# A change to a kernel

A Trainium2 kernel in Tile for eight cores. Each change is traced through the code before it is run; then its result is given, and at the end why.

## The inputs

From the reference program:

~~~python
D_MODEL = 1024
BATCH = 1
SEQ = 1024
DEPTH = 1
D_MIX = D_MODEL
D_A = D_MIX // 2
D_B = D_MIX - D_A
HEADS_A = 4
HEAD_DIM_A = D_A // HEADS_A
HEADS_B = 8
CHUNK = 128
CONV_B_WIDTH = 31
D_FF = 2816
CONV_F_WIDTH = 3
D_IN = 2 * D_A + 2 * D_B
LN_EPS = 1e-5
DEEPNORM_ALPHA = (2.0 * DEPTH) ** 0.25
DEEPNORM_BETA = (8.0 * DEPTH) ** -0.25
kernel_name = "hybrid_sgu_conformer_convffn_deepnorm"
_first_inputs = setup_float32
_narrow_inputs = setup_float32
~~~

The reference program's inputs, by name, type and shape, before any split over the cores:

~~~text
x: bfloat16 [1, 1024, 1024]
w_in: bfloat16 [1024, 2048]
b_in: bfloat16 [2048]
ln_a_g: bfloat16 [4, 128]
ln_a_b: bfloat16 [4, 128]
w_spatial: bfloat16 [4, 128, 128]
b_spatial: bfloat16 [4, 128]
conv_b_w: bfloat16 [31, 512]
conv_b_b: bfloat16 [512]
ln_b_g: bfloat16 [512]
ln_b_b: bfloat16 [512]
w_out: bfloat16 [1024, 1024]
b_out: bfloat16 [1024]
ln1_g: bfloat16 [1024]
ln1_b: bfloat16 [1024]
w_up: bfloat16 [1024, 5632]
conv_f_w: bfloat16 [3, 5632]
conv_f_b: bfloat16 [5632]
w_down: bfloat16 [2816, 1024]
ln2_g: bfloat16 [1024]
ln2_b: bfloat16 [1024]
~~~

## The kernel

This version passes the check below. Lines that stand in the diff are not repeated here, as marked.

~~~python
import numpy as np
import ml_dtypes
import concourse.bass as bass
# ... lines 4 to 9 stand in the diff
ACTF = mybir.ActivationFunctionType
ALPHA = 2.0 ** 0.25
EPS = 1e-5
G8 = [list(range(8))]
DFF = 2816
FF = 352
FFB = [(0, 128), (128, 128), (256, 96)]
RT2 = 0.7071067811865476
SHARD8 = ("core_a", "core_b", "hbm")
def input_shard_spec():
    return {"w_down": (SHARD8, None), "x": (None, SHARD8, None)}
def _consts():
    bf = ml_dtypes.bfloat16
    eye = np.eye(128, dtype=np.float32)
    hi = np.float32(np.float32(ALPHA).astype(bf))
    lo = np.float32(np.float32(ALPHA - float(hi)).astype(bf))
    tri = np.triu(np.ones((128, 128), np.float32))
    sel = np.zeros((128, 2, 32), np.float32)
    comb = np.zeros((128, 128), np.float32)
    for p in range(128):
        for s in range(2):
            sel[p, s, 16 * s + p % 16] = 1.0
        comb[p, p % 32::32] = 0.25
    dm = np.tile(np.eye(32, dtype=np.float32), (4, 1))
    pm = np.zeros((128, 4, 36), np.float32)
# ... lines 35 to 43 stand in the diff
    def __getattr__(self, name):
        fn = getattr(self._eng, name)
        def call(*a, **k):
            ins = fn(*a, **k)
            self._tc.keep_in_program_order(ins)
            return ins
        return call
def kernel(tc, ins, outs):
    nc = tc.nc
    full = lambda h: h[tuple(slice(None) for _ in h.shape)]
    ins = {k: full(v) for k, v in ins.items()}
    outf = full(outs[0]).flatten_outer_dims()
    x = ins["x"].flatten_outer_dims()
# ... lines 57 to 63 stand in the diff
        PS = st.enter_context(tc.tile_pool(name="ps", bufs=8, space=bass.MemoryType.PSUM))
        def bank(dt=F32):
# ... lines 66 to 118 stand in the diff
        mhalf = sb([128, 4], F32, "mhalf")
        V.memset(mhalf[:], -0.5)
        yb = sb([128, 2, 264], BF, "yb")
        V.memset(yb[:, :, 0:8], 0.0)
        def dummy(n):
# ... lines 124 to 163 stand in the diff
                for i in range(4):
# ... lines 165 to 174 stand in the diff
                T.matmul(b[32 * i:32 * i + 32, g * 64:g * 64 + 36], tp[:, g * 32:(g + 1) * 32],
                         perm[:, i * 36:(i + 1) * 36], start=(g == 0), stop=True, skip_group_check=True,
                         tile_position=(0, 32 * i))
        Vt = sb([128, 2, 36], BF, "Vt")
        V.tensor_copy(Vt[:], b[:, 0:128].rearrange("p (g r) -> p g r", g=2)[:, :, 0:36])
        W = [sb([128, 36, 32], BF, f"W{g}") for g in range(2)]
# ... lines 181 to 260 stand in the diff
                     skip_group_check=True)
            for g in range(2):
                for e in range(9):
                    o0 = 128 * hh + 8 - e
                    T.matmul(pc[:, g * 128:(g + 1) * 128], yb[:, g, o0:o0 + 128],
                             W[g][:, 4 * e:4 * e + 4, :].rearrange("p j c -> p (j c)"),
                             start=False, stop=(e == 8), skip_group_check=True)
            A.copy(cs[hh][:].rearrange("q j (g c) -> q g j c", g=2),
# ... lines 269 to 319 stand in the diff
        rb = W2.tile([128, 1], F32, name="rb")
        V.bn_stats(s6[:], ybf)
        V.bn_aggr(mv[:], s6[:])
        V.tensor_scalar(rb[:], mv[:, 1:2], EPS, None, ALU.add)
        G.tensor_tensor(rb[:], rb[:], mhalf[:, 0:1], ALU.pow)
        cm = sb([128, 512], BF, "cm")
# ... lines 326 to 388 stand in the diff
            c = gv * 3 + b
# ... lines 390 to 398 stand in the diff
            c = gv * 3 + b
            h = hbig[hf][:, c, :]
            t1 = W2.tile([128, 512], BF, name="t1")
            V.scalar_tensor_tensor(t1[:n, :], h[:n, 1:513], fT[:n, c, 1:2], t[:n, :], ALU.mult, ALU.add)
            t2 = W2.tile([128, 512], BF, name=f"t2{gv}")
            V.scalar_tensor_tensor(t2[:n, :], h[:n, 0:512], fT[:n, c, 0:1], t1[:n, :], ALU.mult, ALU.add)
            return t2
        def silu(tg, b):
            n = FFB[b][1]
            s = W2.tile([128, 512], BF, name="sl")
            A.activation(s[:n, :], tg[:n, :], ACTF.Silu)
            return s
        def gate(s, tv, b, hf):
            n = FFB[b][1]
            rr = "p (r s t) -> p s r t"
            V.tensor_tensor(gT[hf][b][:n, :].rearrange("p (s r t) -> p s r t", s=4, r=8),
                            s[:n, :].rearrange(rr, r=8, s=4), tv[:n, :].rearrange(rr, r=8, s=4), ALU.mult)
        def down_mm(hf, s, bs, pp):
            for b in bs:
                o, n = FFB[b]
                for c in range(2):
                    T.matmul(pp[c][:], gT[hf][b][:n, s * 128:(s + 1) * 128], wd[b][:n, c * 512:(c + 1) * 512],
                             start=(b == 0), stop=(b == 2))
        def down_out(hf, s, pp, engs):
            sl = hf * 4 + s
            sd = W2.tile([128, 1024], BF, name="sd")
            for c in range(2):
                if engs[c] == "a":
                    A.mul(sd[:, c * 512:(c + 1) * 512], pp[c][:], 1.0 / ALPHA)
                else:
                    V.tensor_scalar(sd[:, c * 512:(c + 1) * 512], pp[c][:], 1.0 / ALPHA, None, ALU.mult)
            send(parts[sl][:], sd[:], S_PT + sl, rearrange="R (S t) c -> S (R t) c", sizes={"t": 16})
        def fin_res(r):
            hf, q = r // 2, r % 2
# ... lines 433 to 440 stand in the diff
            for s in range(2):
                for c in range(4):
# ... lines 443 to 456 stand in the diff
            V.tensor_scalar(m[:, 3:4], m[:, 2:3], -1.0, EPS / (ALPHA * ALPHA), ALU.mult, ALU.add)
            G.tensor_tensor(m[:, 3:4], m[:, 3:4], mhalf[:, 0:1], ALU.pow)
            o1 = W2.tile([128, 256], F32, name="o1")
# ... lines 460 to 476 stand in the diff
            if pend is not None:
                tg, tv, b, hf = pend
                gate(silu(tg, b), tv, b, hf)
                pend = None
        def block(b, hf, pss):
            nonlocal pend
            t0 = [evac(pss[gv], gv, b, hf) for gv in range(2)]
            t2 = [taps(t0[gv], gv, b, hf) for gv in range(2)]
            flush()
            pend = (t2[0], t2[1], b, hf)
        def up_h1(b):
            pss = [bank(), bank()]
            for gv in range(2):
                for k in range(8):
                    up_mm(pss[gv], gv, b, 1, k)
            return pss
        block(0, 0, [banks[0, 0], banks[1, 0]])
        block(1, 0, [banks[0, 1], banks[1, 1]])
        p0 = up_h1(0)
        block(2, 0, [banks[0, 2], banks[1, 2]])
        p1 = up_h1(1)
        block(0, 1, p0)
        p2 = up_h1(2)
        block(1, 1, p1)
        def down(hf, s, engs):
# ... lines 502 to 526 stand in the diff
~~~

## The check

Each version is built for the chip and then run in the instruction-level simulator with its race detector on. The run must end, and the outputs must be finite and agree with the reference within bounds. A version can fail by a data race, a semaphore race, a deadlock, NaN or inf, wrong values, a read of memory that it has not written, or a refusal by the build. The simulator fills memory that was never written with NaN and refuses most reads of bytes that still belong to an earlier tile. Tile gives a tile its slot at its first write; tiles of one tag take their slots in the order in which the code first writes them, while other ready work may be reordered; a deadlock over slots is found when the kernel is built. The race detector takes semaphore waits and drains, with what follows from them, as order. Queue order serves between TensorE's matmuls and transposes, except in the row-tile case below; on another engine it does not order a compute instruction's write after an earlier compute instruction's read, whatever the distance. It also counts as data races, when nothing orders them, two engines on one PSUM bank and 32-partition quadrant, reads included; two matmuls from different row tiles of one tiling mode into one bank and quadrant; and two Pool instructions in which different Q7 cores both read or both write the same 16 partitions, the cores being counted from each operand's start partition. A wait on an engine's compute instruction covers its earlier compute instructions. Most reads of SBUF or PSUM bytes last written under another tensor's name are refused, padding included.

## Change 1, to the kernel above

~~~diff
--- before.py
+++ after.py
@@ -4,6 +4,8 @@
 import concourse.tile as tile
 from contextlib import ExitStack
 from concourse import mybir
+from concourse.libnrt import PhysicalAddress, logical_to_physical_core_id
+from concourse.kernels.custom_comms.operand import get_peer_info
 BF = mybir.dt.bfloat16
 F32 = mybir.dt.float32
 ALU = mybir.AluOpType
@@ -35,9 +37,9 @@
     for i in range(4):
         for s in range(31):
             pm[s, i, 30 - s + i] = 1.0
-    rest = np.concatenate(
-        [hi * eye, lo * eye, tri, comb, sel.reshape(128, 64), dm, pm.reshape(128, 144)], axis=1)
-    return eye.astype(bf), rest.astype(bf)
+    early = np.concatenate([eye, dm, pm.reshape(128, 144)], axis=1)
+    rest = np.concatenate([hi * eye, lo * eye, tri, comb, sel.reshape(128, 64)], axis=1)
+    return early.astype(bf), rest.astype(bf)
 class _InOrder:
     def __init__(self, tc, eng):
         self._tc, self._eng = tc, eng
@@ -57,7 +59,7 @@
     eye_c, rest_c = _consts()
     eye_d = nc.inline_tensor(eye_c, name="eyed")
     rest_d = nc.inline_tensor(rest_c, name="restd")
-    T, V, A, G = (_InOrder(tc, e) for e in (nc.tensor, nc.vector, nc.scalar, nc.gpsimd))
+    T, V, A, G, S = (_InOrder(tc, e) for e in (nc.tensor, nc.vector, nc.scalar, nc.gpsimd, nc.sync))
     with ExitStack() as st:
         P = st.enter_context(tc.tile_pool(name="p", bufs=1))
         W2 = st.enter_context(tc.tile_pool(name="w2", bufs=3))
@@ -66,53 +68,48 @@
             return PS.tile([128, 512 if dt == F32 else 1024], dt, tag="b", name="bank")
         def sb(shape, dt=BF, name=None, tag=None):
             return P.tile(shape, dt, name=name, tag=tag or name)
-        xin = [sb([128, 2048], BF, f"xin{i}") for i in range(4)]
-        x1all = [sb([128, 8, 256], BF, f"x1all{i}") for i in range(4)]
+        xin = [sb([128, n], BF, f"xin{i}") for i, n in enumerate((2048, 2048, 2048, 1024, 1024))]
+        x1all = [sb([128, 8, n], BF, f"x1all{i}") for i, n in enumerate((128, 128, 256, 256, 256))]
         parts = [sb([128, 1024], BF, f"part{i}") for i in range(8)]
         gath = [sb([128, 8, 256], BF, f"gath{i}") for i in range(4)]
         rybt = sb([128, 8, 64], BF, "rybt")
         ryat = sb([128, 8, 64], BF, "ryat")
         xs = sb([128, 1024], BF, "xs")
-        nc.sync.dma_start(out=xs[:], in_=x[:, :])
-        ident = sb([128, 128], BF, "ident")
-        A.dma_start(out=ident[:], in_=eye_d[:, :])
+        S.dma_start(out=xs[:], in_=x[:, :])
+        early = sb([128, 304], BF, "early")
+        ident, dmask, perm = early[:, 0:128], early[:, 128:160], early[:31, 160:304]
+        A.dma_start(out=early[:], in_=eye_d[:, :])
         pid = nc.partition_id()
         hv = pid % 2
         head = pid // 2
         cc = st.enter_context(tc.collective(
             replica_groups=G8,
             shared_outs=[t[:] for t in xin + x1all + parts + gath + [rybt, ryat]],
-            sems=23))
+            sems=26))
         sems = list(cc.sems)
-        S_X, S_CB, S_YA, S_X1, S_PT, S_G = 0, 4, 6, 7, 11, 19
+        S_X, S_CB, S_YA, S_X1, S_PT, S_G = 0, 5, 7, 8, 13, 21
         def send(dst, src, sem, wait=None, **kw):
             inc = cc.remote_dma_broadcast_einops(dst, src, remote_sem=sems[sem], **kw)
             tc.keep_in_program_order(cc.last_trigger)
             cc.wait_inc(sems[sem], inc, acquire=[dst if wait is None else wait])
         w_in = ins["w_in"].rearrange("(k p) n -> p k n", p=128)
-        rest = sb([128, 752], BF, "rest")
-        ahi, alo, tri, comb = (rest[:, i * 128:(i + 1) * 128] for i in range(4))
-        sel = rest[:, 512:576]
-        dmask = rest[:, 576:608]
-        perm = rest[:31, 608:752]
         wzb = sb([128, 8, 2, 64], BF, "wzb")
         for ag in (1, 0):
-            nc.sync.dma_start(out=wzb[:, :, ag, :], in_=w_in[:, :, bass.ds(pid * 64 + 1024 + 512 * ag, 64)])
-        wuv = sb([128, 8, 2, 128], BF, "wuv")
-        for i in (1, 0):
-            nc.sync.dma_start(out=wuv[:, :, i, :], in_=w_in[:, :, bass.ds(head * 128 + 512 * i, 128)])
-        A.dma_start(out=rest[:], in_=rest_d[:, :])
+            S.dma_start(out=wzb[:, :, ag, :], in_=w_in[:, :, bass.ds(pid * 64 + 1024 + 512 * ag, 64)])
+        wv = [sb([128, 4, 128], BF, f"wv{i}") for i in range(2)]
+        for i in range(2):
+            S.dma_start(out=wv[i][:], in_=w_in[:, 4 * i:4 * i + 4, bass.ds(head * 128 + 512, 128)])
+        zz = sb([128, 512], BF, "zz")
+        V.memset(zz[:], 0.0)
         ones = sb([1, 512], BF, "ones")
         V.memset(ones[:], 1.0)
-        zz = sb([128, 512], BF, "zz")
-        V.memset(zz[:], 0.0)
         bi = ins["b_in"].rearrange("(q c) -> q c", c=512).rearrange("(o q) c -> o q c", o=1)
         bag = sb([1, 2, 64], BF, "bag")
         G.dma_start(out=bag[:], in_=bi[:, 2:4, bass.ds(pid * 64, 64)])
+        tp = sb([31, 64], BF, "tp")
+        G.dma_start(out=tp[:], in_=ins["conv_b_w"][:, bass.ds(pid * 64, 64)])
         buv = sb([1, 2, 128], BF, "buv")
         G.dma_start(out=buv[:], in_=bi[:, 0:2, bass.ds(head * 128, 128)])
-        tp = sb([31, 64], BF, "tp")
-        G.dma_start(out=tp[:], in_=ins["conv_b_w"][:, bass.ds(pid * 64, 64)])
         dsc = sb([1, 8], F32, "dsc")
         V.memset(dsc[:], 0.0)
         A.activation(dsc[:, 0:4], dsc[:, 4:8], ACTF.Sigmoid)
@@ -124,40 +121,20 @@
             d = bank()
             for _ in range(n):
                 T.matmul(d[:], zz[:, 0:128], zz[:], start=True, stop=True)
-        dummy(2)
-        b = bank(BF)
-        for k in range(8):
-            T.transpose(b[:, k * 128:(k + 1) * 128], xs[:, k * 128:(k + 1) * 128], ident[:])
-        xsT = [sb([128, 256], BF, f"xsT{i}") for i in range(4)]
-        for i in range(4):
+        dummy(4)
+        PC = [(0, 2), (2, 2), (4, 2), (6, 1), (7, 1)]
+        where = {k: (i, k - k0) for i, (k0, n) in enumerate(PC) for k in range(k0, k0 + n)}
+        for i, (k0, n) in enumerate(PC):
+            b = bank(BF)
+            for q in range(n):
+                T.transpose(b[:, q * 128:(q + 1) * 128], xs[:, (k0 + q) * 128:(k0 + q + 1) * 128], ident)
+            xsT = sb([128, n * 128], BF, f"xsT{i}")
             if i % 2 == 0:
-                V.tensor_copy(xsT[i][:], b[:, i * 256:(i + 1) * 256])
+                V.tensor_copy(xsT[:], b[:, 0:n * 128])
             else:
-                A.copy(xsT[i][:], b[:, i * 256:(i + 1) * 256])
-            send(xin[i][:].rearrange("p (r f) -> p r f", r=8), xsT[i][:], S_X + i, wait=xin[i][:],
+                A.copy(xsT[:], b[:, 0:n * 128])
+            send(xin[i][:].rearrange("p (r f) -> p r f", r=8), xsT[:], S_X + i, wait=xin[i][:],
                  repeat="R p f -> S p R f")
-        rcb = sb([1, 2, 4, 32], BF, "rcb")
-        src = ins["conv_b_b"].rearrange("(o c) -> o c", o=1)[:, bass.ds(pid * 64, 64)].rearrange("o (g c) -> o g c", g=2)
-        G.dma_start(out=rcb[:], in_=src.unsqueeze(2).broadcast_to([1, 2, 4, 32]))
-        wsn = sb([128, 128], BF, "wsn")
-        G.dma_start(out=wsn[:], in_=ins["w_spatial"][bass.ds(head, 1), :, :].rearrange("o t s -> t (o s)"))
-        gab = sb([128, 2, 128], BF, "gab")
-        for i, nm in enumerate(("ln_a_g", "ln_a_b")):
-            G.dma_start(out=gab[:, i, :], in_=ins[nm][bass.ds(head, 1), :].broadcast_to([128, 128]))
-        rbs = sb([1, 128], BF, "rbs")
-        G.dma_start(out=rbs[:], in_=ins["b_spatial"][bass.ds(head, 1), :])
-        gbb = sb([128, 512], BF, "gbb")
-        G.dma_start(out=gbb[:], in_=ins["ln_b_g"].partition_broadcast(128))
-        rlb = sb([1, 512], BF, "rlb")
-        G.dma_start(out=rlb[:], in_=ins["ln_b_b"].rearrange("(o c) -> o c", o=1))
-        rbo = sb([1, 1024], BF, "rbo")
-        G.dma_start(out=rbo[:], in_=ins["b_out"].rearrange("(o c) -> o c", o=1))
-        vr = sb([16, 128], BF, "vr")
-        G.dma_start(out=vr[0:8, :], in_=ins["ln1_g"].rearrange("(r c) -> r c", c=128))
-        G.dma_start(out=vr[8:16, :], in_=ins["ln1_b"].rearrange("(r c) -> r c", c=128))
-        fr = sb([4, 2, FF], BF, "fr")
-        G.dma_start(out=fr[0:3, :, :], in_=ins["conv_f_w"].rearrange("j (g c) -> j g c", g=2)[:, :, bass.ds(pid * FF, FF)])
-        G.dma_start(out=fr[3:4, :, :], in_=ins["conv_f_b"].rearrange("(o g c) -> o g c", o=1, g=2)[:, :, bass.ds(pid * FF, FF)])
         pg, pa, pv, pu = bank(), bank(), bank(), bank()
         for ag, ps in ((1, pg), (0, pa)):
             for grp in range(2):
@@ -165,10 +142,6 @@
                     T.matmul(ps[32 * i:32 * i + 32, grp * 256:(grp + 1) * 256], bag[:, ag, grp * 32:(grp + 1) * 32],
                              ones[:, 0:256], start=(grp == 0), stop=False, skip_group_check=True,
                              tile_position=(0, 32 * i))
-        for c in range(4):
-            T.matmul(pv[:, c * 128:(c + 1) * 128], ones[:, 0:128], buv[:, 1, :], start=(c == 0), stop=False,
-                     skip_group_check=True)
-        T.matmul(pu[:], buv[:, 0, :], ones[:], start=True, stop=False, skip_group_check=True)
         b = bank()
         for g in range(2):
             for i in range(4):
@@ -181,80 +154,103 @@
         for g in range(2):
             V.tensor_tensor(W[g][:], Vt[:, g, :].unsqueeze(2).broadcast_to([128, 36, 32]),
                             dmask.unsqueeze(1).broadcast_to([128, 36, 32]), ALU.mult)
+        for c in range(4):
+            T.matmul(pv[:, c * 128:(c + 1) * 128], ones[:, 0:128], buv[:, 1, :], start=(c == 0), stop=False,
+                     skip_group_check=True)
+        T.matmul(pu[:], buv[:, 0, :], ones[:], start=True, stop=False, skip_group_check=True)
         dummy(6)
+        def blk(k):
+            i, q = where[k]
+            return xin[i], q * 128, PC[i][1] * 128
         def mm_zb(k):
-            xt = xin[k // 2][:].rearrange("p (r f) -> p r f", r=8)
+            t, o, w = blk(k)
+            xt = t[:].rearrange("p (r f) -> p r f", r=8)
             for ag, ps in ((1, pg), (0, pa)):
                 for grp in range(2):
                     for i in range(4):
                         T.matmul(ps[32 * i:32 * i + 32, grp * 256:(grp + 1) * 256],
-                                 wzb[:, k, ag, grp * 32:(grp + 1) * 32],
-                                 xt[:, :, (k % 2) * 128 + i:(k % 2) * 128 + 128:4],
+                                 wzb[:, k, ag, grp * 32:(grp + 1) * 32], xt[:, :, o + i:o + 128:4],
                                  start=False, stop=(k == 7), skip_group_check=True, tile_position=(0, 32 * i))
         def mm_v(k):
+            t, o, w = blk(k)
             for c in range(4):
-                T.matmul(pv[:, c * 128:(c + 1) * 128],
-                         xin[k // 2][:, bass.ds(hv * 1024 + (c * 256 + (k % 2) * 128), 128)], wuv[:, k, 1, :],
-                         start=False, stop=(k == 7), skip_group_check=True)
+                T.matmul(pv[:, c * 128:(c + 1) * 128], t[:, bass.ds(hv * (4 * w) + (c * w + o), 128)],
+                         wv[k // 4][:, k % 4, :], start=False, stop=(k == 7), skip_group_check=True)
         def mm_u(k):
-            xt = xin[k // 2][:].rearrange("p (r f) -> p r f", r=8)
-            T.matmul(pu[:], wuv[:, k, 0, :], xt[:, bass.ds(hv * 4, 4), (k % 2) * 128:(k % 2) * 128 + 128],
+            t, o, w = blk(k)
+            xt = t[:].rearrange("p (r f) -> p r f", r=8)
+            T.matmul(pu[:], wu[:, k, :], xt[:, bass.ds(hv * 4, 4), o:o + 128],
                      start=False, stop=(k == 7), skip_group_check=True)
         for k in range(6):
             mm_zb(k)
             mm_v(k)
-        for k in (6, 7):
-            mm_zb(k)
-        for k in (6, 7):
-            mm_v(k)
-        xoT = sb([128, 8, 128], BF, "xoT")
-        for i in range(4):
-            for h in range(2):
-                for kk in range(2):
-                    G.tensor_copy(xoT[:, 2 * i + kk, 64 * h:64 * h + 64],
-                                  xin[i][:, bass.ds(head * 256 + hv * 64 + (h * 1024 + kk * 128), 64)])
+        mm_zb(6)
+        mm_zb(7)
+        mm_v(6)
+        mm_v(7)
         w_out = ins["w_out"].rearrange("(k p) n -> p k n", p=128)
         wo = [sb([128, 4, 1024], BF, f"wo{i}") for i in range(2)]
         w_up = ins["w_up"].rearrange("(k p) n -> p k n", p=128)
         wup = [sb([128, 8, FF], BF, f"wup{i}") for i in range(2)]
         wd = [sb([128, 1024], BF, f"wd{i}") for i in range(3)]
-        V.tensor_copy(wo[0][0:1, 0, 0:1], xin[3][0:1, 0:1])
+        wu = sb([128, 8, 128], BF, "wu")
+        V.tensor_copy(wu[0:1, 0, 0:1], xin[4][0:1, 0:1])
+        S.dma_start(out=wu[:], in_=w_in[:, :, bass.ds(head * 128, 128)])
+        wsn = sb([128, 128], BF, "wsn")
+        S.dma_start(out=wsn[:], in_=ins["w_spatial"][bass.ds(head, 1), :, :].rearrange("o t s -> t (o s)"))
+        rest = sb([128, 576], BF, "rest")
+        ahi, alo, tri, comb = (rest[:, i * 128:(i + 1) * 128] for i in range(4))
+        sel = rest[:, 512:576]
+        S.dma_start(out=rest[:], in_=rest_d[:, :])
         for i in range(2):
-            nc.sync.dma_start(out=wo[i][:], in_=w_out[:, 4 * i:4 * i + 4, :])
-        for i in range(2):
-            nc.sync.dma_start(out=wup[i][:], in_=w_up[:, :, bass.ds(pid * FF + i * DFF, FF)])
+            for h in range(2):
+                S.dma_start(out=wo[i][:, 2 * h:2 * h + 2, :], in_=w_out[:, 4 * i + 2 * h:4 * i + 2 * h + 2, :])
+        for h in range(2):
+            for i in range(2):
+                S.dma_start(out=wup[i][:, 4 * h:4 * h + 4, :], in_=w_up[:, 4 * h:4 * h + 4, bass.ds(pid * FF + i * DFF, FF)])
         for i, (o, n) in enumerate(FFB):
-            nc.sync.dma_start(out=wd[i][:n, :], in_=ins["w_down"][o:o + n, :])
+            S.dma_start(out=wd[i][:n, :], in_=ins["w_down"][o:o + n, :])
         g2b = sb([128, 2, 256], BF, "g2b")
         for i, nm in enumerate(("ln2_g", "ln2_b")):
             for c in range(4):
-                nc.sync.dma_start(out=g2b[32 * c:32 * c + 32, i, :], in_=ins[nm][256 * c:256 * c + 256].partition_broadcast(32))
-        for k in range(8):
-            mm_u(k)
-        sg = sb([128, 512], F32, "sg")
-        A.activation(sg[:], pg[:], ACTF.Sigmoid)
-        for g in range(2):
-            V.tensor_tensor(yb[:, g, 8:264], pa[:, g * 256:(g + 1) * 256], sg[:, g * 256:(g + 1) * 256], ALU.mult)
+                S.dma_start(out=g2b[32 * c:32 * c + 32, i, :], in_=ins[nm][256 * c:256 * c + 256].partition_broadcast(32))
+        rcb = sb([1, 2, 4, 32], BF, "rcb")
+        src = ins["conv_b_b"].rearrange("(o c) -> o c", o=1)[:, bass.ds(pid * 64, 64)].rearrange("o (g c) -> o g c", g=2)
+        G.dma_start(out=rcb[:], in_=src.unsqueeze(2).broadcast_to([1, 2, 4, 32]))
+        gab = sb([128, 2, 128], BF, "gab")
+        for i, nm in enumerate(("ln_a_g", "ln_a_b")):
+            G.dma_start(out=gab[:, i, :], in_=ins[nm][bass.ds(head, 1), :].broadcast_to([128, 128]))
+        rbs = sb([1, 128], BF, "rbs")
+        G.dma_start(out=rbs[:], in_=ins["b_spatial"][bass.ds(head, 1), :])
+        rbo = sb([1, 1024], BF, "rbo")
+        G.dma_start(out=rbo[:], in_=ins["b_out"].rearrange("(o c) -> o c", o=1))
+        gbb = sb([128, 512], BF, "gbb")
+        G.dma_start(out=gbb[:], in_=ins["ln_b_g"].partition_broadcast(128))
+        rlb = sb([1, 512], BF, "rlb")
+        G.dma_start(out=rlb[:], in_=ins["ln_b_b"].rearrange("(o c) -> o c", o=1))
+        xoT = sb([128, 8, 128], BF, "xoT")
+        vr = sb([16, 128], BF, "vr")
+        fr = sb([4, 2, FF], BF, "fr")
+        def pool_late():
+            for k in range(8):
+                t, o, w = blk(k)
+                for h in range(2):
+                    G.tensor_copy(xoT[:, k, 64 * h:64 * h + 64],
+                                  t[:, bass.ds(head * w + hv * 64 + (h * 4 * w + o), 64)])
+            G.dma_start(out=vr[0:8, :], in_=ins["ln1_g"].rearrange("(r c) -> r c", c=128))
+            G.dma_start(out=vr[8:16, :], in_=ins["ln1_b"].rearrange("(r c) -> r c", c=128))
+            G.dma_start(out=fr[0:3, :, :], in_=ins["conv_f_w"].rearrange("j (g c) -> j g c", g=2)[:, :, bass.ds(pid * FF, FF)])
+            G.dma_start(out=fr[3:4, :, :], in_=ins["conv_f_b"].rearrange("(o g c) -> o g c", o=1, g=2)[:, :, bass.ds(pid * FF, FF)])
+        dummy(4)
+        sg = sb([128, 2, 256], F32, "sg")
+        cs = [sb([128, 4, 64], BF, f"cs{hh}") for hh in range(2)]
+        pg3, pa3 = (p[:].rearrange("p (g m) -> p g m", g=2) for p in (pg, pa))
+        for hh in range(2):
+            ms = slice(128 * hh, 128 * hh + 128)
+            A.activation(sg[:, :, ms], pg3[:, :, ms], ACTF.Sigmoid)
+            V.tensor_tensor(yb[:, :, 8 + 128 * hh:136 + 128 * hh], pa3[:, :, ms], sg[:, :, ms], ALU.mult)
         ev = sb([128, 512], F32, "ev")
         A.activation(ev[:], pv[:], ACTF.Erf, scale=RT2)
-        eu = sb([128, 512], F32, "eu")
-        A.activation(eu[:], pu[:], ACTF.Erf, scale=RT2)
-        A.activation(dsc[:, 0:4], dsc[:, 4:8], ACTF.Silu)
-        vg = sb([128, 4, 128], F32, "vg")
-        V.scalar_tensor_tensor(vg[:].rearrange("p h d -> p (h d)"), ev[:], 1.0, pv[:], ALU.add, ALU.mult)
-        s6 = sb([128, 4, 6], F32, "s6a")
-        mva = sb([128, 4, 2], F32, "mva")
-        for c in range(4):
-            V.bn_stats(s6[:, c, :], vg[:, c, :])
-        for c in range(4):
-            V.bn_aggr(mva[:, c, :], s6[:, c, :])
-        ra = sb([128, 4], F32, "ra")
-        V.tensor_scalar(ra[:], mva[:, :, 1], 4 * EPS, None, ALU.add)
-        G.tensor_tensor(ra[:], ra[:], mhalf[:], ALU.pow)
-        vm = sb([128, 4, 128], BF, "vm")
-        for c in range(4):
-            V.scalar_tensor_tensor(vm[:, c, :], vg[:, c, :], mva[:, c, 0:1], gab[:, 0, :], ALU.subtract, ALU.mult)
-        cs = [sb([128, 4, 64], BF, f"cs{hh}") for hh in range(2)]
         for hh in range(2):
             pc = bank()
             T.matmul(pc[:, 0:256], ones[:, 0:128], rcb[:].rearrange("o g j c -> o (g j c)"), start=True, stop=False,
@@ -269,51 +265,46 @@
                    pc[:, 0:256].rearrange("q (g j c) -> q g j c", g=2, j=4))
             send(rybt[64 * hh:64 * hh + 64, :, :], cs[hh][:], S_CB + hh,
                  rearrange="R (S m) j c -> S (m j) R c", sizes={"m": 16})
+        vg = sb([128, 4, 128], F32, "vg")
+        V.scalar_tensor_tensor(vg[:].rearrange("p h d -> p (h d)"), ev[:], 1.0, pv[:], ALU.add, ALU.mult)
+        s6 = sb([128, 4, 6], F32, "s6a")
+        mva = sb([128, 4, 2], F32, "mva")
+        for c in range(4):
+            V.bn_stats(s6[:, c, :], vg[:, c, :])
+        for c in range(4):
+            V.bn_aggr(mva[:, c, :], s6[:, c, :])
+        ra = sb([128, 4], F32, "ra")
+        V.tensor_scalar(ra[:], mva[:, :, 1], 4 * EPS, None, ALU.add)
+        G.tensor_tensor(ra[:], ra[:], mhalf[:], ALU.pow)
+        pool_late()
+        vm = sb([128, 4, 128], BF, "vm")
+        for c in range(4):
+            V.scalar_tensor_tensor(vm[:, c, :], vg[:, c, :], mva[:, c, 0:1], gab[:, 0, :], ALU.subtract, ALU.mult)
         wsT = sb([128, 128], BF, "wsT")
         b = bank(BF)
-        T.transpose(b[:, 0:128], wsn[:], ident[:])
+        T.transpose(b[:, 0:128], wsn[:], ident)
         V.tensor_tensor(wsT[:], b[:, 0:128], tri, ALU.mult)
+        for k in range(8):
+            mm_u(k)
+        eu = sb([128, 512], F32, "eu")
+        A.activation(eu[:], pu[:], ACTF.Erf, scale=RT2)
+        A.activation(dsc[:, 0:4], dsc[:, 4:8], ACTF.Silu)
         psv = bank()
         psv3 = psv[:].rearrange("p (c t) -> p c t", c=4)
         T.matmul(psv3, ones[:, 0:128], rbs[:].unsqueeze(1).broadcast_to([1, 4, 128]), start=True, stop=False,
                  skip_group_check=True)
         T.matmul(psv3, gab[:, 1, :], wsT[:].unsqueeze(1).broadcast_to([128, 4, 128]), start=False, stop=False,
                  skip_group_check=True)
-        u2 = sb([128, 512], BF, "u2")
-        V.scalar_tensor_tensor(u2[:], eu[:], 1.0, pu[:], ALU.add, ALU.mult)
         wsr = sb([128, 4, 128], BF, "wsr")
         for c in range(4):
             V.tensor_scalar(wsr[:, c, :], wsT[:], ra[:, c:c + 1], None, ALU.mult)
             T.matmul(psv[:, c * 128:(c + 1) * 128], vm[:, c, :], wsr[:, c, :], start=False, stop=True,
                      skip_group_check=True)
+        u2 = sb([128, 512], BF, "u2")
+        V.scalar_tensor_tensor(u2[:], eu[:], 1.0, pu[:], ALU.add, ALU.mult)
         ya = sb([128, 512], BF, "ya")
         V.scalar_tensor_tensor(ya[:], u2[:], 0.5, psv[:], ALU.mult, ALU.mult)
         send(ryat[:], ya[:], S_YA, rearrange="R p (S t) -> S p R t", sizes={"t": 64})
-        po = [bank(), bank()]
-        for hf in range(2):
-            T.matmul(po[hf][:], ones[:, 0:128], rbo[:, hf * 512:(hf + 1) * 512], start=True, stop=False,
-                     skip_group_check=True)
-            for q in range(4):
-                k = hf * 4 + q
-                for a in (ahi, alo):
-                    T.matmul(po[hf][:, q * 128:(q + 1) * 128], xoT[:, k, :], a,
-                             start=False, stop=False, skip_group_check=True)
-        b = bank(BF)
-        T.transpose(b[:, 0:16], vr[:], ident[:16, :16])
-        vT = sb([128, 16], F32, "vT")
-        V.tensor_copy(vT[:], b[:, 0:16])
-        fT = sb([128, 6, 4], F32, "fT")
-        b = bank(BF)
-        for gv in range(2):
-            for q, (o, n) in enumerate(FFB):
-                i = gv * 3 + q
-                T.transpose(b[:n, i * 4:i * 4 + 4], fr[:, gv, o:o + n], ident[:4, :4])
-        for n, sl in ((96, slice(0, 6)), ):
-            V.tensor_copy(fT[:n, sl, :], b[:n, 0:24].rearrange("p (i j) -> p i j", j=4))
-        for i in (0, 3):
-            V.tensor_copy(fT[96:128, i:i + 2, :], b[96:128, i * 4:i * 4 + 8].rearrange("p (i j) -> p i j", j=4))
-        cbf = sb([128, 128], F32, "cbf")
-        G.tensor_copy(cbf[:], comb)
         ybf = rybt[:].rearrange("p r c -> p (r c)")
         s6 = W2.tile([128, 6], F32, name="s6b")
         mv = W2.tile([128, 2], F32, name="mvb")
@@ -326,63 +317,101 @@
         V.scalar_tensor_tensor(cm[:], ybf, mv[:, 0:1], gbb[:], ALU.subtract, ALU.mult)
         cn = sb([128, 512], BF, "cn")
         V.tensor_scalar(cn[:], cm[:], rb[:], None, ALU.mult)
+        po = [bank(), bank()]
+        for hf in range(2):
+            T.matmul(po[hf][:], ones[:, 0:128], rbo[:, hf * 512:(hf + 1) * 512], start=True, stop=False,
+                     skip_group_check=True)
+            for q in range(4):
+                k = hf * 4 + q
+                for a in (ahi, alo):
+                    T.matmul(po[hf][:, q * 128:(q + 1) * 128], xoT[:, k, :], a,
+                             start=False, stop=False, skip_group_check=True)
         pb = bank()
         for bk in range(4):
             T.matmul(pb[:, bk * 128:(bk + 1) * 128], rlb[:, bk * 128:(bk + 1) * 128], ones[:, 0:128],
                      start=(bk == 0), stop=False, skip_group_check=True)
         yaT = ryat[:].rearrange("p (h f) t -> p h (f t)", h=4)
-        for k in range(4):
+        def mm_ya(k):
             for hf in range(2):
                 T.matmul(po[hf][:], yaT[:, k, :], wo[0][:, k, hf * 512:(hf + 1) * 512], start=False, stop=False,
                          skip_group_check=True)
-        dummy(4)
+        mm_ya(0)
+        mm_ya(1)
         for bk in range(4):
-            T.matmul(pb[:, bk * 128:(bk + 1) * 128], cn[:, bk * 128:(bk + 1) * 128], ident[:], start=False, stop=True,
+            T.matmul(pb[:, bk * 128:(bk + 1) * 128], cn[:, bk * 128:(bk + 1) * 128], ident, start=False, stop=True,
                      skip_group_check=True)
         yT = sb([128, 512], BF, "yT")
         A.activation(yT[:], pb[:], ACTF.Silu)
-        dummy(2)
-        for hf in range(2):
+        mm_ya(2)
+        mm_ya(3)
+        quarters = [(0, 0, 512), (1, 0, 256), (1, 256, 512)]
+        for hf, c0, c1 in quarters:
             for k in range(4):
-                T.matmul(po[hf][:], yT[:, k * 128:(k + 1) * 128], wo[1][:, k, hf * 512:(hf + 1) * 512],
+                T.matmul(po[hf][:, c0:c1], yT[:, k * 128:(k + 1) * 128], wo[1][:, k, hf * 512 + c0:hf * 512 + c1],
                          start=False, stop=(k == 3), skip_group_check=True)
-        s12 = W2.tile([128, 2, 6], F32, name="s12")
-        for hf in range(2):
-            V.bn_stats(s12[:, hf, :], po[hf][:])
+        b = bank(BF)
+        T.transpose(b[:, 0:16], vr[:], ident[:16, :16])
+        vT = sb([128, 16], F32, "vT")
+        fT = sb([128, 6, 4], F32, "fT")
+        b2 = bank(BF)
+        for gv in range(2):
+            for q, (o, n) in enumerate(FFB):
+                i = gv * 3 + q
+                T.transpose(b2[:n, i * 4:i * 4 + 4], fr[:, gv, o:o + n], ident[:4, :4])
+        s12 = W2.tile([128, 3, 6], F32, name="s12")
+        V.tensor_copy(vT[:], b[:, 0:16])
+        for i, (hf, c0, c1) in enumerate(quarters):
+            V.bn_stats(s12[:, i, :], po[hf][:, c0:c1])
         mv = W2.tile([128, 2], F32, name="mv1")
         r1 = W2.tile([128, 1], F32, name="r1")
         nb = W2.tile([128, 1], F32, name="nb")
         V.bn_aggr(mv[:], s12[:].rearrange("p a b -> p (a b)"))
         V.tensor_scalar(r1[:], mv[:, 1:2], EPS, None, ALU.add)
         G.tensor_tensor(r1[:], r1[:], mhalf[:, 0:1], ALU.pow)
+        V.tensor_copy(fT[:96, :, :], b2[:96, 0:24].rearrange("p (i j) -> p i j", j=4))
         V.scalar_tensor_tensor(nb[:], mv[:, 0:1], -1.0, r1[:], ALU.mult, ALU.mult)
         xn = sb([128, 1024], BF, "xn")
-        dummy(5)
-        for i in range(4):
-            src = po[i // 2][:, (i % 2) * 256:(i % 2) * 256 + 256]
+        dummy(4)
+        X1P = [(0, 1), (1, 1), (2, 2), (4, 2), (6, 2)]
+        x1s = [sb([128, n * 128], BF, f"x1s{i}") for i, (k0, n) in enumerate(X1P)]
+        x1w = {k: (i, (k - k0) * 128) for i, (k0, n) in enumerate(X1P) for k in range(k0, k0 + n)}
+        def norm(i, c0, c1):
+            src = po[c0 // 512][:, c0 % 512:(c1 - 1) % 512 + 1]
             if i % 2 == 1:
-                A.activation(xn[:, i * 256:(i + 1) * 256], src, ACTF.Identity, bias=nb[:], scale=r1[:])
+                A.activation(xn[:, c0:c1], src, ACTF.Identity, bias=nb[:], scale=r1[:])
             else:
-                V.tensor_scalar(xn[:, i * 256:(i + 1) * 256], src, mv[:, 0:1], r1[:], ALU.subtract, ALU.mult)
-        x1s = [sb([128, 256], BF, f"x1s{i}") for i in range(4)]
-        for i in range(4):
+                V.tensor_scalar(xn[:, c0:c1], src, mv[:, 0:1], r1[:], ALU.subtract, ALU.mult)
+        norm(0, 0, 128)
+        norm(1, 128, 256)
+        norm(2, 256, 512)
+        norm(3, 512, 768)
+        norm(4, 768, 1024)
+        for i, (k0, n) in enumerate(X1P):
             b = bank(BF)
-            for q in range(2):
-                k = 2 * i + q
-                T.transpose(b[:, q * 128:(q + 1) * 128], xn[:, k * 128:(k + 1) * 128], ident[:])
-            V.tensor_scalar(x1s[i][:, 0:128], b[:, 0:128], vT[:, 2 * i:2 * i + 1],
-                            vT[:, 8 + 2 * i:9 + 2 * i], ALU.mult, ALU.add)
-            A.activation(x1s[i][:, 128:256], b[:, 128:256], ACTF.Identity,
-                         bias=vT[:, 9 + 2 * i:10 + 2 * i], scale=vT[:, 1 + 2 * i:2 + 2 * i])
+            for q in range(n):
+                k = k0 + q
+                T.transpose(b[:, q * 128:(q + 1) * 128], xn[:, k * 128:(k + 1) * 128], ident)
+            for q in range(n):
+                k = k0 + q
+                cl = slice(q * 128, (q + 1) * 128)
+                if k % 2 == 0:
+                    V.tensor_scalar(x1s[i][:, cl], b[:, cl], vT[:, k:k + 1], vT[:, 8 + k:9 + k], ALU.mult, ALU.add)
+                else:
+                    A.activation(x1s[i][:, cl], b[:, cl], ACTF.Identity, bias=vT[:, 8 + k:9 + k], scale=vT[:, k:k + 1])
             send(x1all[i][:], x1s[i][:], S_X1 + i, repeat="R p f -> S p R f")
-        gTb = sb([128, 6, 512], BF, "gTb", "xin0")
+        for i in (0, 3):
+            V.tensor_copy(fT[96:128, i:i + 2, :], b2[96:128, i * 4:i * 4 + 8].rearrange("p (i j) -> p i j", j=4))
+        cbf = sb([128, 128], F32, "cbf")
+        G.tensor_copy(cbf[:], comb)
+        dummy(8)
+        gTb = sb([128, 6, 512], BF, "gTb")
         gT = [[gTb[:, h * 3 + b, :] for b in range(3)] for h in range(2)]
         hbig = [sb([128, 6, 514], BF, f"hbig{i}") for i in range(2)]
         V.memset(hbig[0][:, :, 0:2], 0.0)
         def up_mm(ps, gv, b, hf, k):
             o, n = FFB[b]
-            T.matmul(ps[:n, :], wup[gv][:, k, o:o + n],
-                     x1all[k // 2][:, :, (k % 2) * 128 + hf * 64:(k % 2) * 128 + hf * 64 + 64],
+            i, c = x1w[k]
+            T.matmul(ps[:n, :], wup[gv][:, k, o:o + n], x1all[i][:, :, c + hf * 64:c + hf * 64 + 64],
                      start=(k == 0), stop=(k == 7))
         def evac(ps, gv, b, hf):
             n = FFB[b][1]
@@ -390,9 +419,9 @@
             h = hbig[hf][:, c, :]
             A.copy(h[:n, 2:514], ps[:n, :])
             t = W2.tile([128, 512], BF, name=f"t0{gv}")
-            A.activation(t[:n, :], ps[:n, :], ACTF.Identity, bias=fT[:n, c, 3:4], scale=fT[:n, c, 2:3])
+            G.tensor_scalar(t[:n, :], h[:n, 2:514], fT[:n, c, 2:3], fT[:n, c, 3:4], ALU.mult, ALU.add)
             if hf == 1:
-                G.tensor_copy(h[:n, 0:2], hbig[0][:n, c, 512:514])
+                A.copy(h[:n, 0:2], hbig[0][:n, c, 512:514])
             return t
         def taps(t, gv, b, hf):
             n = FFB[b][1]
@@ -433,8 +462,9 @@
             pf = bank()
             for kk in range(2):
                 for c in range(4):
-                    o = kk * 128 + hf * 64 + 32 * q
-                    T.matmul(pf[32 * c:32 * c + 32, kk * 128:(kk + 1) * 128], x1s[c][:, o:o + 32], ident[:],
+                    i, o = x1w[2 * c + kk]
+                    o += hf * 64 + 32 * q
+                    T.matmul(pf[32 * c:32 * c + 32, kk * 128:(kk + 1) * 128], x1s[i][:, o:o + 32], ident,
                              start=(kk == 0), stop=False, skip_group_check=True, tile_position=(0, 32 * c))
             return pf
         def fin_sum(r, pf):
@@ -443,14 +473,18 @@
                     T.matmul(pf[32 * c:32 * c + 32, 0:256], sel[:, 32 * s:32 * s + 32],
                              parts[2 * r + s][:, 256 * c:256 * c + 256],
                              start=False, stop=(s == 1), skip_group_check=True, tile_position=(0, 32 * c))
-        def fin_ln(r, pf):
+        def fin_stats(r, pf):
             s6 = W2.tile([128, 6], F32, name="s6f")
             mv = W2.tile([128, 2], F32, name="mvf")
             V.bn_stats(s6[:], pf[:, 0:256])
             V.bn_aggr(mv[:], s6[:])
             V.scalar_tensor_tensor(mv[:, 1:2], mv[:, 0:1], mv[:, 0:1], mv[:, 1:2], ALU.mult, ALU.add)
+            return mv
+        def fin_comb(mv):
             ps = bank()
             T.matmul(ps[:, 0:2], cbf[:], mv[:], start=True, stop=True)
+            return ps
+        def fin_norm(r, pf, ps):
             m = W2.tile([128, 4], F32, name="mf")
             V.tensor_copy(m[:, 0:2], ps[:, 0:2])
             V.scalar_tensor_tensor(m[:, 2:3], m[:, 0:1], m[:, 0:1], m[:, 1:2], ALU.mult, ALU.subtract)
@@ -460,17 +494,34 @@
             V.scalar_tensor_tensor(o1[:], pf[:, 0:256], m[:, 0:1], g2b[:, 0, :], ALU.subtract, ALU.mult)
             o = W2.tile([128, 256], BF, name="o")
             V.scalar_tensor_tensor(o[:], o1[:], m[:, 3:4], g2b[:, 1, :], ALU.mult, ALU.add)
-            send(gath[r][:], o[:], S_G + r, repeat="R p c -> S p R c")
+            return o
+        def store(r):
             hf, q = r // 2, r % 2
             dst = outf[hf * 512:(hf + 1) * 512, :].rearrange("(n q r) (c f) -> q c r n f", n=8, q=2, c=4)
             for c in range(4):
-                nc.sync.dma_start(out=dst[q, c], in_=gath[r][32 * c:32 * c + 32, :, :])
+                S.dma_start(out=dst[q, c], in_=gath[r][32 * c:32 * c + 32, :, :])
+        def gather(r, o):
+            send(gath[r][:], o[:], S_G + r, repeat="R p c -> S p R c")
+            store(r)
+        def gather_p2p(r, o):
+            for arm in tc.SwitchCoreId([mybir.EngineType.Pool], n=128):
+                me = arm.logical % 8
+                to = PhysicalAddress.from_phys(logical_to_physical_core_id(arm.logical - me, 0), node_id=arm.node_id_4)
+                mask = get_peer_info(arm.pa, to).peer_dma_mask
+                cc.remote_dma(gath[r][:, me, :], o[:], remote_sem=sems[S_G + r], pid=to.pnc, routing_id=to.rid,
+                              dma_engine_mask=mask)
+                if me == 0:
+                    n = 0
+                    for p in range(8):
+                        pp = PhysicalAddress.from_phys(logical_to_physical_core_id(arm.logical + p, 0), node_id=arm.node_id_4)
+                        n += bin(get_peer_info(pp, to).peer_dma_mask).count("1")
+                    cc.wait_inc(sems[S_G + r], n, acquire=[gath[r][:]])
+            store(r)
         banks = {(gv, b): bank() for b in range(3) for gv in range(2)}
-        for i in range(4):
+        for k in range(8):
             for b in range(3):
                 for gv in range(2):
-                    for q in range(2):
-                        up_mm(banks[gv, b], gv, b, 0, 2 * i + q)
+                    up_mm(banks[gv, b], gv, b, 0, k)
         pend = None
         def flush():
             nonlocal pend
@@ -502,25 +553,38 @@
             pp = [bank(), bank()]
             down_mm(hf, s, range(3), pp)
             down_out(hf, s, pp, engs)
+        block(2, 1, p2)
         down(0, 0, "aa")
-        block(2, 1, p2)
+        flush()
         down(0, 1, "aa")
-        flush()
-        down(0, 2, "av")
-        down(0, 3, "av")
+        down(0, 2, "aa")
+        down(0, 3, "aa")
+        pp0, pp1 = [bank(), bank()], [bank(), bank()]
+        down_mm(1, 0, (0, 1), pp0)
+        down_mm(1, 1, (0, 1), pp1)
+        down_mm(1, 0, (2,), pp0)
+        down_out(1, 0, pp0, "aa")
+        down_mm(1, 1, (2,), pp1)
+        down_out(1, 1, pp1, "aa")
         f0 = fin_res(0)
         fin_sum(0, f0)
-        down(1, 0, "av")
-        fin_ln(0, f0)
-        down(1, 1, "av")
+        m0 = fin_stats(0, f0)
         f1 = fin_res(1)
         fin_sum(1, f1)
-        down(1, 2, "av")
-        fin_ln(1, f1)
+        m1 = fin_stats(1, f1)
+        down(1, 2, "aa")
+        c0 = fin_comb(m0)
+        gather(0, fin_norm(0, f0, c0))
+        c1 = fin_comb(m1)
+        gather(1, fin_norm(1, f1, c1))
         down(1, 3, "av")
         f2 = fin_res(2)
         f3 = fin_res(3)
         fin_sum(2, f2)
-        fin_ln(2, f2)
+        m2 = fin_stats(2, f2)
+        c2 = fin_comb(m2)
+        gather_p2p(2, fin_norm(2, f2, c2))
         fin_sum(3, f3)
-        fin_ln(3, f3)
+        m3 = fin_stats(3, f3)
+        c3 = fin_comb(m3)
+        gather_p2p(3, fin_norm(3, f3, c3))
~~~

### Trace

1. Hunks in order.
- Two imports. The constants regroup: `early` is eye, dm, pm and `rest` is five blocks. `S` wraps nc.sync.
- xin becomes five pieces (2,2,2,1,1 blocks), x1all five pieces (1,1,2,2,2), and sems goes from 23 to 26.
- wuv splits into `wv[2]` and `wu`. Input DMAs move. xsT gets its own bank per piece.
- The bias matmuls for pv/pu move. mm_zb, mm_v and mm_u index through `blk`. wu, wsn and rest load later on S, and xoT, vr and fr move into `pool_late`.
- The sigmoid is halved, conv comes before LN-a, and mm_u, psv and u2 reorder.
- po, pb and the quarters reorder. bn_stats runs in three pieces, and norm and x1s in five. gTb gets its own tag.
- evac's second output moves to Pool, and the halo copy moves to ScalarE.
- fin_ln splits into stats, comb and norm. `gather_p2p` replaces the broadcast for r = 2 and 3. The tail is rescheduled.

2. Semaphores. S_X 0 covers 0..4, S_CB 5 covers 5..6, S_YA is 7, S_X1 8 covers 8..12, S_PT 13 covers 13..20 and S_G 21 covers 21..24. The last index is 24 and 26 are allocated, so no two streams share a slot and one is spare.

3. Constants. early is 128 + 32 + 144 = 304 columns, matching `sb([128, 304])`. ident is 0:128, dmask 128:160 and perm 160:304 on 31 rows. rest is 4*128 + 64 = 576. ident is now an access pattern, and its uses drop `[:]` or slice `[:16, :16]`. Widths and names agree.

4. x blocks. where[0] = (0,0), where[5] = (2,1), where[6] = (3,0) and where[7] = (4,0). For k = 5, w = 256 and o = 128. mm_v with hv = 1, c = 3 starts at 1024 + 768 + 128 = 1920 and ends at 2048, the piece's width. For k = 7, w = 128, the start is 512 + 384 = 896 and the end 1024. The xoT copy for k = 7, head 3, hv 1, h 1 starts at 384 + 64 + 512 = 960 and ends at 1024. All lie inside.

5. Does any late load come after its first reader? `wv[k // 4][:, k % 4, :]` is loaded before mm_v. wu is seeded by `V.tensor_copy(wu[0:1, 0, 0:1], xin[4][0:1, 0:1])`, then loaded by S, then read in mm_u. The seed and the DMA overlap, and Tile orders that pair. `pool_late()` is called before the po matmuls that read xoT and before the vr/fr transposes. cbf is written before fin_comb. Every reader has an earlier writer in program order.

6. PSUM slots, eight. Early live tiles are pg, pa, pv, pu plus the perm bank or a dummy. pg and pa free after yb, and pv after vg. Around pb the live tiles are po (2) and pb, with psv and pu ended by ya. Then b and b2 join po, plus the x1 transposes. At the up stage six banks are taken once po and b2 can drain, because their readers sit earlier on V and A. In the tail pp0, pp1 make four; then f0, f1 with pp make four; then c0, c1; then f2, f3. No release is behind a TensorE write that needs it.

7. PSUM sharing between engines. norm(0) on V and norm(1) on A both read po[0], and even/odd x1s readers share b. Could these collide? The Trainium skill's PSUM page says readers of one bank and quadrant collide as well, but Tile serialises same-bank pairs of two engines within a tensor. The same rule holds bn_stats of po[1][:, 0:256] behind the matmul on columns 256:512. These close.

8. LN pieces. Quarters are 512, 256 and 256 columns and s12 is [128,3,6]. Unequal groups need aggregation that weighs by count; the Trainium skill does not say, and nothing printed shows it to be unweighted. norm slices: norm(3, 512, 768) gives po[1][:, 0:256], and norm(4, 768, 1024) gives 256:512. Correct.

9. x1 indices. x1w[1] = (1,0), x1w[3] = (2,128) and x1w[7] = (4,128). up_mm with hf = 1, k = 7 reads 192:256 of a 256-wide piece. fin_res reaches o = 128 + 64 + 32 = 224, ending at 256. Inside.

10. fT. b2 rows 0:96 are written for all six groups and copied to `fT[:96, :, :]`. Rows 96:128 go to groups 0,1 and 3,4. Groups 2 and 5 use n = 96 only. evac's `G.tensor_scalar` reads SBUF h and fT and writes SBUF t, so Pool touches no PSUM. All its operands start at partition 0, so Q7 cores do not cross.

11. Tail order. down(0, s) needs gT[0][2], gated by the flush inside block(0,1). block(2,1) stays pending until the `flush()` after down(0,0), which precedes every down_mm(1, ...). W2 tags hold at most two live mvf tiles of three, and o's fourth tile waits on an earlier send only.

12. gather_p2p. `to` is built from `arm.logical - me`, which for every core of a group of eight is that group's core 0. `cc.remote_dma(gath[r][:, me, :], o[:], ... pid=to.pnc ...)` therefore lands all eight slices of gath[r] on core 0 alone. Core 0 waits for n, the sum of the mask bits of eight senders, so its own store is ordered behind arrival. On core 0 the slots 0..7 are disjoint and complete.

13. What do cores 1 to 7 hold in gath[2] and gath[3]? The old line was `send(gath[r][:], o[:], S_G + r, repeat="R p c -> S p R c")`, which filled every core. Now no line writes these two tiles there. Yet `store(r)` stands outside the arms, so all eight cores run `S.dma_start(out=dst[q, c], in_=gath[r][32 * c:32 * c + 32, :, :])`. With no `me == 0` guard, seven cores copy never-written SBUF, NaN in this simulator, into their output rows 512 to 1023. No wait closes this either.

14. Does that count? The kernel prints a shard spec for inputs only, and outs[0] is the full tensor on each core. If only core 0's copy is compared, the NaN copies are harmless. No printed line says so, and the deliberate address to core 0 is the one hint that it might be. The check asks for finite outputs and for no read of unwritten memory.

15. Weighing. Index arithmetic, banks, semaphores and load order close. The remaining fault is certain on every schedule: on cores 1..7 the stores for r = 2 and r = 3 put fill values into the output. The forecast is a failure by NaN in an output, with a real chance of a pass if the comparison takes core 0 only.

Verdict before the run: it produces NaN or inf (chance of passing: 45 in 100).

### Result

The version read memory that it had not written, or went out of bounds.

~~~text
concourse.bass_interp.WorkerFailure: Worker process crashed during simulation: 2 (exit code 1), 3 (exit code 1), 4 (exit code 1), 5 (exit code 1), 6 (exit code 1), 7 (exit code 1), 8 (exit code 1)
Worker 2 raised RuntimeError: Attempt to read data for sbuf tensor gath2_123 (id: 26) accessed memory that's uninitialized
(The other workers' errors are in this exception's `raised`, and on stderr.)
~~~

## Trying a fix

Step 13 found it: the message's `gath2` is `gath[2]`, and workers 2 to 8 are likely the seven cores other than core 0, which `pid=to.pnc` leaves unfilled before `store(2)`. `gath[3]` has the same slip. `gather` gives each storing core its eight slices.

~~~diff
--- before.py
+++ after.py
@@ -584,7 +584,7 @@
         m2 = fin_stats(2, f2)
         c2 = fin_comb(m2)
-        gather_p2p(2, fin_norm(2, f2, c2))
+        gather(2, fin_norm(2, f2, c2))
         fin_sum(3, f3)
         m3 = fin_stats(3, f3)
         c3 = fin_comb(m3)
-        gather_p2p(3, fin_norm(3, f3, c3))
+        gather(3, fin_norm(3, f3, c3))
~~~

`gather` pushes `o` into every core's `gath[r]` and makes the later store wait for all senders, as it already does for r = 0 and 1. The slots S_G + 2 and S_G + 3 are indices 23 and 24 of 26, so no count clashes. The rest of the rescheduled change stays. The abort may have hidden a value error, such as the unequal pieces of `s12`, or a race; since the kernel had run to its tail, a race weighs little. Chance of passing: 86 in 100.

The patched version passed the check.

The run confirms that filling `gath[2]` and `gath[3]` on all eight cores removes the refused read; the patched version was not run on a chip. The patch cures the fault and gives up one part of the change, the direct sends to core 0 for r = 2 and 3. `gather_p2p` stays defined but uncalled. Whether `store` limited to core 0 would pass was not run.

## Why change 1 failed

The deciding rule comes from the check: most reads of SBUF that was never written are refused, a store's among them. A wait could not help the seven cores, since a semaphore count puts no bytes in a tile. Before the change the broadcast `send(gath[r][:], o[:], S_G + r, repeat="R p c -> S p R c")` gave each of these reads its writer on every core.

A chip would copy whatever SBUF held into rows 512 to 1023 of those cores' outputs. If only the first core's rows are used, that does no harm there, and only the checker would object (not run).

The trace in hindsight. The forecast was right about a failure and its cause, but wrong about how it shows. Step 13 decided it.

False there: "copy never-written SBUF, NaN in this simulator, into their output rows". The read itself is refused, so nothing is copied. Step 14 errs likewise in "the NaN copies are harmless", and step 15 in "put fill values into the output" and "a failure by NaN in an output": the store stops the run before any comparison, so the pass it allowed for a core 0 comparison was not open.

Step 14's doubt about which cores' outputs are compared stays open: the patched version fills them all. Step 8 left the weighing in `bn_aggr` open; the patched version keeps those unequal pieces and agrees with the reference within bounds.

To carry over. When a broadcast is replaced by sends to one core, check that each later read of the destination on the other cores is guarded or has its own writer. In this simulator a store's read of unwritten SBUF is refused at the read, before any NaN can reach an output.
